# Two-half MLP with fused final norm: ordering of the sum-of-squares pass on the scalar engine

A Trainium2 kernel in raw Bass, reviewed for correctness before it was run.

## The reference

~~~python
import jax, jax.numpy as jnp
from jax import lax
import numpy as np
D_MODEL = 1024
BATCH = 1
SEQ = 2048
DEPTH = 1
DEC_BATCH = 8
DEC_SEQ = 4
PAST_LEN = 4096
PAGE_SIZE = 128
HEAD_DIM = 64
A_HEADS = 4
A_KV_HEADS = 2
A_WINDOW = 128
B_HEADS = 6
B_PATTERNS = ((128, 1), (512, 4), (2048, 16))
B_WINDOW_MAX = 2048
C_HEADS = 6
DECAY_LORA = 64
AAA_LORA = 64
GATE_LORA = 128
D_FF = 4 * D_MODEL
Q_BLOCK = 128
RMS_EPS = 1e-5
GN_EPS = 64e-5
A_Q = A_HEADS * HEAD_DIM
A_KV = A_KV_HEADS * HEAD_DIM
B_W = B_HEADS * HEAD_DIM
C_W = C_HEADS * HEAD_DIM
C_PROJ = 3 * C_W + DECAY_LORA + AAA_LORA + GATE_LORA
IN_COLS = A_Q + 2 * A_KV + 3 * B_W + C_PROJ
MIX_W = A_Q + B_W + C_W
IN_SPLITS = (A_Q, A_Q + A_KV, A_Q + 2 * A_KV, A_Q + 2 * A_KV + B_W,
             A_Q + 2 * A_KV + 2 * B_W, A_Q + 2 * A_KV + 3 * B_W)
C_SPLITS = (C_W, 2 * C_W, 3 * C_W, 3 * C_W + DECAY_LORA, 3 * C_W + DECAY_LORA + AAA_LORA)
kernel_name = 'hybrid_swa_sink_dilated_rwkv7_step'
def rmsnorm(x, g):
    xf = x.astype(jnp.float32)
    y = xf * lax.rsqrt(jnp.mean(xf * xf, axis=-1, keepdims=True) + RMS_EPS)
    return (y * g.astype(jnp.float32)).astype(x.dtype)
def banded_attn(q, k, v, n_past, window, sink=None):
    N, L, H, hd = q.shape
    G = k.shape[2]
    rep = H // G
    blk = L if L <= Q_BLOCK else Q_BLOCK
    nb = -(-L // blk)
    Lp = nb * blk
    front = window - n_past
    kv_pad = ((0, 0), (front, Lp - L), (0, 0), (0, 0))
    k = jnp.pad(k, kv_pad)
    v = jnp.pad(v, kv_pad)
    q = jnp.pad(q, ((0, 0), (0, Lp - L), (0, 0), (0, 0))).reshape(N, nb, blk, G, rep, hd)
    span = window + blk
    kidx = jnp.arange(nb)[:, None] * blk + jnp.arange(span)[None, :]
    kb = k[:, kidx]
    vb = v[:, kidx]
    s = jnp.einsum('nbqgrd,nbkgd->nbgrqk', q, kb).astype(jnp.float32) * (hd ** -0.5)
    dist = jnp.arange(blk)[:, None] + window - jnp.arange(span)[None, :]
    mask = ((dist >= 0) & (dist <= window))[None] & (kidx >= front)[:, None, :]
    s = jnp.where(mask[None, :, None, None], s, -jnp.inf)
    m = jnp.max(s, axis=-1)
    if sink is not None:
        sk = sink.astype(jnp.float32).reshape(1, 1, G, rep, 1)
        m = jnp.maximum(m, sk)
    p = jnp.exp(s - m[..., None])
    den = jnp.sum(p, axis=-1)
    if sink is not None:
        den = den + jnp.exp(sk - m)
    o = jnp.einsum('nbgrqk,nbkgd->nbqgrd', p.astype(v.dtype), vb).astype(jnp.float32)
    den_q = jnp.transpose(den, (0, 1, 4, 2, 3))
    o = (o / den_q[..., None]).reshape(N, Lp, H, hd)[:, :L]
    lse = (jnp.transpose(m, (0, 1, 4, 2, 3)) + jnp.log(den_q)).reshape(N, Lp, H)[:, :L]
    return o, lse
def merge_patterns(outs, lses):
    wts = jax.nn.softmax(jnp.stack(lses), axis=0)
    return jnp.sum(wts[..., None] * jnp.stack(outs), axis=0)
def dilated_prompt(q, k, v):
    N, S, H, hd = q.shape
    outs, lses = [], []
    for win, d in B_PATTERNS:
        Ls = S // d
        def to_classes(t):
            return t.reshape(N, Ls, d, H, hd).transpose(0, 2, 1, 3, 4).reshape(N * d, Ls, H, hd)
        o, lse = banded_attn(to_classes(q), to_classes(k), to_classes(v), 0, win // d)
        outs.append(o.reshape(N, d, Ls, H, hd).transpose(0, 2, 1, 3, 4).reshape(N, S, H, hd))
        lses.append(lse.reshape(N, d, Ls, H).transpose(0, 2, 1, 3).reshape(N, S, H))
    return merge_patterns(outs, lses)
def dilated_sample(q, k_all, v_all):
    N, L, H, hd = q.shape
    n_past = k_all.shape[1] - L
    outs, lses = [], []
    for win, d in B_PATTERNS:
        steps = jnp.arange(win // d + 1)
        idx = n_past + jnp.arange(L)[:, None] - steps[None, :] * d
        valid = idx >= 0
        idx = jnp.maximum(idx, 0)
        kg = k_all[:, idx]
        vg = v_all[:, idx]
        s = jnp.einsum('nlhd,nlkhd->nlhk', q, kg).astype(jnp.float32) * (hd ** -0.5)
        s = jnp.where(valid[None, :, None, :], s, -jnp.inf)
        m = jnp.max(s, axis=-1)
        p = jnp.exp(s - m[..., None])
        den = jnp.sum(p, axis=-1)
        o = jnp.einsum('nlhk,nlkhd->nlhd', p.astype(vg.dtype), vg).astype(jnp.float32) / den[..., None]
        outs.append(o)
        lses.append(m + jnp.log(den))
    return merge_patterns(outs, lses)
def wkv_scan(s0, r, w, k, v, kk, a):
    def step(S, inp):
        r_t, w_t, k_t, v_t, kk_t, a_t = inp
        sa = jnp.einsum('nhij,nhj->nhi', S, -kk_t)
        S = S * w_t[:, :, None, :] + sa[..., None] * (kk_t * a_t)[:, :, None, :] + v_t[..., None] * k_t[:, :, None, :]
        return S, jnp.einsum('nhij,nhj->nhi', S, r_t)
    xs = tuple(jnp.swapaxes(t, 0, 1) for t in (r, w, k, v, kk, a))
    s_fin, y = lax.scan(step, s0, xs)
    return jnp.swapaxes(y, 0, 1), s_fin
def rwkv_mixer(zc, z_before, s0, w):
    N, L, _ = zc.shape
    f32 = jnp.float32
    z_prev = jnp.concatenate([z_before[:, None, :].astype(zc.dtype), zc[:, :-1]], axis=1)
    zs = (zc + (z_prev - zc) * w['c_mu'].astype(zc.dtype)).astype(f32)
    r, k, v, zw, za, zg = jnp.split(zs, C_SPLITS, axis=-1)
    w_log = -jax.nn.softplus(-(w['c_w0'].astype(f32) + jnp.tanh(zw) @ w['c_w2'].astype(f32))) - 0.5
    decay = jnp.exp(-jnp.exp(w_log))
    a = jax.nn.sigmoid(w['c_a0'].astype(f32) + za @ w['c_a2'].astype(f32))
    g = jax.nn.sigmoid(zg) @ w['c_g2'].astype(f32)
    heads = lambda t: t.reshape(N, L, C_HEADS, HEAD_DIM)
    kk = heads(k * w['c_k_k'].astype(f32))
    kk = kk / jnp.maximum(jnp.sqrt(jnp.sum(kk * kk, axis=-1, keepdims=True)), 1e-12)
    k = k * (1.0 + (a - 1.0) * w['c_k_a'].astype(f32))
    rh, kh, vh, ah, dh = heads(r), heads(k), heads(v), heads(a), heads(decay)
    y, s_fin = wkv_scan(s0.astype(f32), rh, dh, kh, vh, kk, ah)
    mu = jnp.mean(y, axis=-1, keepdims=True)
    var = jnp.mean(jnp.square(y - mu), axis=-1, keepdims=True)
    ln_w = w['c_ln_w'].astype(f32).reshape(C_HEADS, HEAD_DIM)
    ln_b = w['c_ln_b'].astype(f32).reshape(C_HEADS, HEAD_DIM)
    y = (y - mu) * lax.rsqrt(var + GN_EPS) * ln_w + ln_b
    y = y + jnp.sum(rh * kh * w['c_r_k'].astype(f32), axis=-1, keepdims=True) * vh
    return y.reshape(N, L, C_W) * g, s_fin
def trunk_layer(x, w, past):
    N, L, _ = x.shape
    h = rmsnorm(x, w['norm1_g'])
    proj = jnp.einsum('nld,dc->nlc', h, w['w_in'])
    qa, ka, va, qb, kb, vb, zc = jnp.split(proj, IN_SPLITS, axis=-1)
    qa = qa.reshape(N, L, A_HEADS, HEAD_DIM)
    ka = ka.reshape(N, L, A_KV_HEADS, HEAD_DIM)
    va = va.reshape(N, L, A_KV_HEADS, HEAD_DIM)
    qb = qb.reshape(N, L, B_HEADS, HEAD_DIM)
    kb = kb.reshape(N, L, B_HEADS, HEAD_DIM)
    vb = vb.reshape(N, L, B_HEADS, HEAD_DIM)
    if past is None:
        oa, _ = banded_attn(qa, ka, va, 0, A_WINDOW, w['a_sink'])
        ob = dilated_prompt(qb, kb, vb)
        z_before = jnp.zeros((N, C_PROJ), zc.dtype)
        s0 = jnp.zeros((N, C_HEADS, HEAD_DIM, HEAD_DIM), jnp.float32)
    else:
        ca_k, ca_v, cb_k, cb_v, s0, z_before = past
        ka_all = jnp.concatenate([ca_k.astype(ka.dtype), ka], axis=1)
        va_all = jnp.concatenate([ca_v.astype(va.dtype), va], axis=1)
        oa, _ = banded_attn(qa, ka_all, va_all, ca_k.shape[1], A_WINDOW, w['a_sink'])
        kb_all = jnp.concatenate([cb_k.astype(kb.dtype), kb], axis=1)
        vb_all = jnp.concatenate([cb_v.astype(vb.dtype), vb], axis=1)
        ob = dilated_sample(qb, kb_all, vb_all)
    oc, s_fin = rwkv_mixer(zc, z_before, s0, w)
    mix = jnp.concatenate([oa.reshape(N, L, A_Q), ob.reshape(N, L, B_W), oc], axis=-1).astype(x.dtype)
    x = x + jnp.einsum('nlc,cd->nld', mix, w['w_out'])
    u = jnp.einsum('nld,df->nlf', rmsnorm(x, w['norm2_g']), w['mlp_up'])
    x = x + jnp.einsum('nlf,fd->nld', jnp.square(jax.nn.relu(u)), w['mlp_down'])
    if past is None:
        ra = min(A_WINDOW, L)
        rb = min(B_WINDOW_MAX, L)
        new = (ka[:, L - ra:], va[:, L - ra:], kb[:, L - rb:], vb[:, L - rb:], s_fin, zc[:, -1])
    else:
        new = (ka, va, kb, vb, s_fin, zc[:, -1])
    return x, new
def setup_inputs(seed: int = 0) -> dict:
    key = jax.random.key(seed)
    ks = jax.random.split(key, 32)
    f32 = jnp.float32
    nrm = lambda kk, shape, scale: jax.random.normal(kk, shape, f32) * scale
    pa = min(A_WINDOW, PAST_LEN)
    pb = min(B_WINDOW_MAX, PAST_LEN)
    return {
        'x_prompt': nrm(ks[0], (BATCH, SEQ, D_MODEL), 1.0),
        'x_sample': nrm(ks[1], (DEC_BATCH, DEC_SEQ, D_MODEL), 1.0),
        'cache_a_k': nrm(ks[2], (DEPTH, DEC_BATCH, pa, A_KV_HEADS, HEAD_DIM), 1.0),
        'cache_a_v': nrm(ks[3], (DEPTH, DEC_BATCH, pa, A_KV_HEADS, HEAD_DIM), 1.0),
        'cache_b_k': nrm(ks[4], (DEPTH, DEC_BATCH, pb, B_HEADS, HEAD_DIM), 1.0),
        'cache_b_v': nrm(ks[5], (DEPTH, DEC_BATCH, pb, B_HEADS, HEAD_DIM), 1.0),
        'state_c_wkv': nrm(ks[6], (DEPTH, DEC_BATCH, C_HEADS, HEAD_DIM, HEAD_DIM), 0.3),
        'state_c_shift': nrm(ks[7], (DEPTH, DEC_BATCH, C_PROJ), 1.0),
        'norm1_g': 1.0 + nrm(ks[8], (DEPTH, D_MODEL), 0.02),
        'norm2_g': 1.0 + nrm(ks[9], (DEPTH, D_MODEL), 0.02),
        'w_in': nrm(ks[10], (DEPTH, D_MODEL, IN_COLS), D_MODEL ** -0.5),
        'w_out': nrm(ks[11], (DEPTH, MIX_W, D_MODEL), MIX_W ** -0.5),
        'a_sink': nrm(ks[12], (DEPTH, A_HEADS), 0.5),
        'c_mu': jax.random.uniform(ks[13], (DEPTH, C_PROJ), f32),
        'c_w0': jax.random.uniform(ks[14], (DEPTH, C_W), f32, -4.0, 1.0),
        'c_w2': nrm(ks[15], (DEPTH, DECAY_LORA, C_W), 0.5 * DECAY_LORA ** -0.5),
        'c_a0': nrm(ks[16], (DEPTH, C_W), 0.5),
        'c_a2': nrm(ks[17], (DEPTH, AAA_LORA, C_W), 0.5 * AAA_LORA ** -0.5),
        'c_g2': nrm(ks[18], (DEPTH, GATE_LORA, C_W), GATE_LORA ** -0.5),
        'c_k_k': 0.85 + nrm(ks[19], (DEPTH, C_W), 0.05),
        'c_k_a': 1.0 + nrm(ks[20], (DEPTH, C_W), 0.05),
        'c_r_k': nrm(ks[21], (DEPTH, C_HEADS, HEAD_DIM), 0.1),
        'c_ln_w': 1.0 + nrm(ks[22], (DEPTH, C_W), 0.02),
        'c_ln_b': nrm(ks[23], (DEPTH, C_W), 0.02),
        'mlp_up': nrm(ks[24], (DEPTH, D_MODEL, D_FF), D_MODEL ** -0.5),
        'mlp_down': nrm(ks[25], (DEPTH, D_FF, D_MODEL), D_FF ** -0.5),
        'final_norm_g': 1.0 + nrm(ks[26], (D_MODEL,), 0.02),
    }
def reference(x_prompt, x_sample, cache_a_k, cache_a_v, cache_b_k, cache_b_v, state_c_wkv, state_c_shift,
              norm1_g, norm2_g, w_in, w_out, a_sink, c_mu, c_w0, c_w2, c_a0, c_a2, c_g2, c_k_k, c_k_a, c_r_k,
              c_ln_w, c_ln_b, mlp_up, mlp_down, final_norm_g):
    stacked = {'norm1_g': norm1_g, 'norm2_g': norm2_g, 'w_in': w_in, 'w_out': w_out, 'a_sink': a_sink,
               'c_mu': c_mu, 'c_w0': c_w0, 'c_w2': c_w2, 'c_a0': c_a0, 'c_a2': c_a2, 'c_g2': c_g2,
               'c_k_k': c_k_k, 'c_k_a': c_k_a, 'c_r_k': c_r_k, 'c_ln_w': c_ln_w, 'c_ln_b': c_ln_b,
               'mlp_up': mlp_up, 'mlp_down': mlp_down}
    yp, ys = x_prompt, x_sample
    p_new, s_new = [], []
    for l in range(DEPTH):
        w = {name: arr[l] for name, arr in stacked.items()}
        yp, st_p = trunk_layer(yp, w, None)
        ys, st_s = trunk_layer(ys, w, (cache_a_k[l], cache_a_v[l], cache_b_k[l], cache_b_v[l],
                                       state_c_wkv[l], state_c_shift[l]))
        p_new.append(st_p)
        s_new.append(st_s)
    p_a_k, p_a_v, p_b_k, p_b_v, p_c_wkv, p_c_shift = [jnp.stack(t) for t in zip(*p_new)]
    s_a_k, s_a_v, s_b_k, s_b_v, s_c_wkv, s_c_shift = [jnp.stack(t) for t in zip(*s_new)]
    y_prompt = rmsnorm(yp, final_norm_g)
    y_sample = rmsnorm(ys, final_norm_g)
    return (y_prompt, y_sample, p_a_k, p_a_v, p_b_k, p_b_v, p_c_wkv, p_c_shift,
            s_a_k, s_a_v, s_b_k, s_b_v, s_c_wkv, s_c_shift)
_drawn_inputs = setup_inputs
def setup_inputs(seed=0):
    import zlib
    import numpy as np
    out = dict(_drawn_inputs(seed))
    spreads = {}
    factors = {'norm2_g': 9.163,
     'a_sink': 158.173,
     'c_ln_w': 21.747,
     'c_ln_b': 21.556,
     'final_norm_g': 21.521,
     'cache_a_k': 2.698,
     'cache_b_k': 2.861,
     'c_r_k': 5.29}
    for name, (base, spread) in spreads.items():
        noise = np.random.default_rng([zlib.crc32(name.encode()), seed]).standard_normal(out[name].shape)
        drawn = base * np.exp(spread * noise) if base else spread * noise
        out[name] = __import__('jax').numpy.asarray(drawn.astype(out[name].dtype))
    for name, factor in factors.items():
        out[name] = (out[name] * factor).astype(out[name].dtype)
    return out
~~~

## The kernel before

This version failed with a data race:

~~~text
RaceCondition: Single-core race (core 0)
WRITE(m_uh) without proper synchronization with prior op WRITE(m_uh) which is Activation instruction #1013, but this WRITE is only synchronized with Activation instructions through #1012.
Prior Instruction I-24251 : ACT Activation wait:S[m_y_added]>=242 out=[dt.float32r@m_uh_set:[[4224, 128], [1, 1024]], dt.float32@m_stat_set:[[27, 128], [1, 1]]] in=[dt.float32@m_y_set:[[8192, 128], [1, 1024]], 0, 1, 0] func=ActivationFunctionType.Square  update:S[m_squared]++1
Current Instruction I-24253 : ACT Activation wait:S[m_y_added]>=244 out=[dt.float32r@m_uh_set:[[4224, 128], [1, 1024]], dt.float32@m_stat_set+1:[[27, 128], [1, 1]]] in=[dt.float32@m_y_set+1024:[[8192, 128], [1, 1024]], 0, 1, 0] func=ActivationFunctionType.Square  update:S[m_squared]++1
~~~

Parts that the change does not touch are left out, as marked.

~~~python
from collections import namedtuple
from contextlib import ExitStack
import numpy as np
import concourse.bass as bass
from concourse import mybir
F32 = mybir.dt.float32
F32R = mybir.dt.float32r
ACT = mybir.ActivationFunctionType
ALU = mybir.AluOpType
AX = mybir.AxisListType
P = 128
D = 1024
KC = D // P
SEQ, NB, NQ = 2048, 8, 4
NS = NB * NQ
T = SEQ + NS
TG = 416
NG = T // TG
HD = 64
FMB = 20
ZC0 = 9
NV = 512
EPS = 1e-5
class Scope:
    def __init__(self, nc, ctx, outer):
        self.nc, self.ctx, self.outer = nc, ctx, outer
    def sb(self, name, shape, dt=F32):
        return self.ctx.enter_context(self.nc.sbuf_tensor(name, shape, dt))
    def ps(self, name, shape):
        return self.ctx.enter_context(self.nc.psum_tensor(name, shape, F32))
    def sem(self, name):
        handle = self.outer.enter_context(self.nc.semaphore(name))
# ... lines 33 to 44 left out
def project(nc, outer, xT, g1, ones, w_fm, w_v, projT, vtok):
    with ExitStack() as ctx:
# ... lines 47 to 59 left out
        with ExitStack() as start:
            xs = [start.enter_context(nc.sbuf_tensor(f"p1_xs{i}", [P, KH, TG], F32)) for i in range(NX)]
            part = start.enter_context(nc.sbuf_tensor("p1_part", [P, TG], F32))
# ... lines 63 to 72 left out
        w_in = [s.sem(f"p1_w_in{i}") for i in range(2)]
        squared = s.sem("p1_squared")
        halved = s.sem("p1_halved")
        folded = s.sem("p1_folded")
# ... lines 77 to 90 left out
        NT = SEQ // P + 1
# ... lines 92 to 94 left out
        VP = KC * NV // (KC * P)
# ... lines 96 to 213 left out
        def _(act):
# ... lines 215 to 227 left out
            def square(gi):
                for h in (2 * gi, 2 * gi + 1):
                    act.wait_ge(h_low, (h + 1) * KH)
                    act.activation(xs[h % NX][:, :, :], xs[h % NX][:, :, :], ACT.Square).then_inc(squared, 1)
            def root(gi):
                act.wait_ge(summed, gi + 1)
# ... lines 234 to 332 left out
        def _(pool):
            for gi in range(NG):
                for h, out in ((2 * gi, rs[:, cols(gi)]), (2 * gi + 1, part[:, :])):
                    x = xs[h % NX]
                    pool.wait_ge(squared, h + 1)
                    pool.tensor_tensor(x[:, 0:2, :], x[:, 0:2, :], x[:, 2:4, :], ALU.add).then_inc(halved, 1)
                    pool.wait_ge(halved, h + 1)
# ... lines 340 to 342 left out
TQ = SEQ // P
SCALE = HD ** -0.5
A_PAIRS, B_PAIRS = 2, 3
PAIRS = A_PAIRS + B_PAIRS
QB = [0, 1, 3, 4, 5]
KB = [2, 2, 6, 7, 8]
LAG = 2
NCL = 4
CQ = P // NCL
CK = SEQ // NCL
def prompt_attention(nc, outer, projT, vtok, mask_w, mask_0, sinks, ident, mixT):
    tiles = [(u, t) for u in range(PAIRS) for t in range(TQ)]
    NM = len(tiles)
# ... lines 356 to 370 left out
    NSUP = NM // NCL
    with ExitStack() as ctx:
# ... lines 373 to 379 left out
        NMO = 3
# ... lines 381 to 388 left out
        RW, PW = 4, 6
        row = [s.sb(f"p2_row{i}", [P, 1 + CK + 2 * P]) for i in range(RW)]
        prob = [s.sb(f"p2_prob{i}", [P, 1 + CK + 2 * P]) for i in range(PW)]
        DW = 8
        diag = s.sb("p2_diag", [P, DW, P])
        NPN = 3
# ... lines 395 to 400 left out
        NSB = 4
# ... lines 402 to 798 left out
NKC = 896
NKB = NKC + NQ
NTB = NKC // P
A_WIN = 128
NKA = A_WIN + NQ + 1
def sample_attention(nc, outer, projT, vtok, kbT, vb, kaT, va, mask_b, mask_a, sink_a, ident, mixT):
    RB, RA = 6 * NQ, 4 * NQ
    NBUF = 3
# ... lines 807 to 1029 left out
def sample_masks():
# ... lines 1031 to 1034 left out
    return (np.tile(mb, (6, 1)).astype(np.float32),
            np.ascontiguousarray(np.broadcast_to(np.tile(ma, (4, 1))[:, None, :], (4 * NQ, NB, NKA - 1))).astype(np.float32))
NP3 = 3
NZ = 11
GN_EPS = 64e-5
DECAY = float(np.exp(-0.5))
# ... lines 1041 to 1056 left out
def rwkv(nc, outer, tag, sample, src, shift0, state0, cst, wts, mixT, col0, state_out):
    nb, nq = (NB, NQ) if sample else (1, 256)
    W = nb * nq
    C = NS if sample else 64
# ... lines 1061 to 1064 left out
    U = nc_ * NP3
# ... lines 1066 to 1069 left out
    with ExitStack() as ctx:
# ... lines 1071 to 1077 left out
        NPAR = 1 if sample else 2
# ... lines 1079 to 1111 left out
        GA = s.sb(n_("GA"), [P, 2, nc_, NP3, 2, C])
        GB = s.sb(n_("GB"), [P, 2, nc_, NP3, 2, C])
# ... lines 1114 to 1116 left out
        ML = s.sb(n_("ML"), [P, len(levels), U, C])
# ... lines 1118 to 1130 left out
        V = Steps(s.sem(n_("vector_step")))
        S = Steps(s.sem(n_("scalar_step")))
        E = Steps(s.sem(n_("tensor_step")))
        G = Steps(s.sem(n_("pool_step")))
# ... lines 1135 to 1147 left out
        LL = len(levels)
        PIECES = 10
# ... lines 1150 to 1173 left out
        def tensor_walk(e):
            W_ = lambda st, name, seg: st.wait(e, name, seg)
# ... lines 1176 to 1362 left out
        def scalar_walk(e):
            W_ = lambda st, name, seg: st.wait(e, name, seg)
# ... lines 1365 to 1441 left out
        def vector_walk(e):
            W_ = lambda st, name, seg: st.wait(e, name, seg)
# ... lines 1444 to 1546 left out
            def levels_of(seg, g, between, after):
                G_ = seg * ngr + g
# ... lines 1549 to 1615 left out
        def pool_walk(e):
            W_ = lambda st, name, seg: st.wait(e, name, seg)
# ... lines 1618 to 1637 left out
            def levels_of(seg, g, between, after):
                G_ = seg * ngr + g
# ... lines 1640 to 1752 left out
def out_project(nc, outer, mixT, xtok, w_o, g2, ident, x2, h2T):
    NT = SEQ // P + 1
    tiles = [(P * i, P) for i in range(SEQ // P)] + [(SEQ, NS)]
    with ExitStack() as ctx:
        s = Scope(nc, ctx, outer)
        WP = 2
# ... lines 1759 to 1921 left out
FFB = 32
SUP = 2
NSUP = FFB // SUP
# ... lines 1925 to 1933 left out
def mlp(nc, outer, h2T, x2, w_up, w_dn, fg, sel, y_out):
    W = SEQ // 2 + NS
    NT, ND, NR = SEQ // 2 // P, 4, 3
    NU = 2 * NT
# ... lines 1938 to 1943 left out
    with ExitStack() as ctx:
# ... lines 1945 to 1986 left out
        u_low = s.sem(n_("u_low"))
        u_tail = s.sem(n_("u_tail"))
        down_done = s.sem(n_("down_done"))
        y_added = s.sem(n_("y_added"))
        tail_done = s.sem(n_("tail_done"))
        tail_out = s.sem(n_("tail_out"))
        squared = s.sem(n_("squared"))
        rooted = s.sem(n_("rooted"))
        inverted = s.sem(n_("inverted"))
        normed = s.sem(n_("normed"))
        out_st = [s.sem(n_(f"out_st{i}")) for i in range(NT)]
        tail_st = s.sem(n_("tail_st"))
        block = ctx.enter_context(nc.Block())
        first, second = halves
        width = lambda H: sum(n for _, n in H.groups)
        finals = [0, 1, 2, 3, NT, 4, 5, 6, 7]
        ys = lambda a: sq[0:NS].rearrange("p a b -> p (a b)") if a == NT else y[:, a, :]
        rows = lambda a: NS if a == NT else P
        @block.sync
        def _(sp):
            def load_h(H, k):
                n = H.index * KC + k
                if n >= NR:
                    sp.wait_ge(h_low, n - NR + 1)
                w = width(H)
                sp.dma_start(hr[n % NR][:, 0:w], h2T[k, :, H.c0:H.c0 + w]).then_inc(h_in[n % NR], 16)
            def load_up(n, m, j):
                sp.wait_ge(wu_low, n - 1)
                sp.dma_start(wur[:, j], w_up[m]).then_inc(wu_in[j], 16)
            def load_down(n, m, j, tail=None):
                sp.wait_ge(wd_low, n - 1)
                if tail is not None:
                    sp.wait_ge(down_done, turns(second, tail) + 1)
                sp.dma_start(wdr[:, j], w_dn[m]).then_inc(wd_in[j], 16)
            sp.dma_start(wur[:, 0], w_up[0]).then_inc(wu_in[0], 16)
            for k in range(NR):
                load_h(first, k)
            sp.dma_start(wur[:, 1], w_up[1]).then_inc(wu_in[1], 16)
            for k in range(NR, KC):
                load_h(first, k)
            for j in range(2):
                sp.dma_start(wdr[:, j], w_dn[j]).then_inc(wd_in[j], 16)
            for a in range(NT):
                sp.dma_start(y[:, a, :], x2[P * a:P * a + P, :]).then_inc(y_in, 16)
            sp.dma_start(fgb[:, :], fg).then_inc(fg_in, 16)
            sp.dma_start(pick[:, :, :], sel).then_inc(fg_in, 16)
            for h in range(2):
                sp.dma_start(yt[64 * h:64 * h + NS, :], x2[SEQ:T, h * 512:(h + 1) * 512]).then_inc(tail_in, 16)
            with sp.Fori(0, FFB // 2 - 1) as i:
                for j in range(2):
                    load_up(2 * i + j + 2, 2 * i + j + 2, j)
                for j in range(2):
                    load_down(2 * i + j + 2, 2 * i + j + 2, j)
            for k in range(NR):
                load_h(second, k)
            for j in range(2):
                load_up(FFB + j, j, j)
            for k in range(NR, KC):
                load_h(second, k)
            for j in range(2):
                load_down(FFB + j, j, j)
            for j in range(2):
                load_up(FFB + 2 + j, 2 + j, j)
            for a in range(NT):
                sp.wait_ge(normed, a + 1)
                sp.dma_start(y_out[P * a:P * a + P, :], y[:, a, :]).then_inc(out_st[a], 16)
            for a in range(NT):
                sp.wait_ge(out_st[a], 16)
                sp.dma_start(y[:, a, :], x2[second.c0 + P * a:second.c0 + P * a + P, :]).then_inc(y_in, 16)
            for j in range(2):
                load_down(FFB + 2 + j, 2 + j, j, 0)
            with sp.Fori(1, FFB // 2 - 1) as i:
                for j in range(2):
                    load_up(FFB + 2 * i + j + 2, 2 * i + j + 2, j)
                for j in range(2):
                    load_down(FFB + 2 * i + j + 2, 2 * i + j + 2, j, i)
            for n, a in enumerate(finals):
                sp.wait_ge(normed, NT + n + 1)
                if a == NT:
                    sp.dma_start(y_out[SEQ:T, :], ys(a)).then_inc(tail_st, 16)
                else:
                    r0 = second.c0 + P * a
                    sp.dma_start(y_out[r0:r0 + P, :], y[:, a, :]).then_inc(out_st[a], 16)
            sp.wait_ge(tail_st, 16)
            for a in range(NT):
                sp.wait_ge(out_st[a], 32)
        def passes(pe, out, wh, wl, mh, ml, first, last):
            pe.matmul(out, wh, mh, start=first, stop=False)
            pe.matmul(out, wh, ml, start=False, stop=False)
            return pe.matmul(out, wl, mh, start=False, stop=last)
        @block.tensor
        def _(pe):
            def up(H, sup, start):
                ng = len(H.groups)
                for j in range(SUP):
                    pe.wait_ge(wu_low, blocks(H, sup, j) + 1)
                    for g, (g0, n) in enumerate(H.groups):
                        if start and j == 0 and H.index:
                            pe.wait_ge(relued, H.unit0)
                        elif not (start and j == 0):
                            pe.wait_ge(relued, units(H, sup, j) - ng + g + 1)
                        for k in range(KC):
                            if start and j == 0 and g == 0:
                                pe.wait_ge(h_low, H.index * KC + k + 1)
                            mm = passes(pe, ub[g][:, 0:n], wuh[:, j, k, :], wul[:, j, k, :],
                                        hh[:, k, g0:g0 + n], hl[:, k, g0:g0 + n], k == 0, k == KC - 1)
                        mm.then_inc(up_done, 1)
            def collect():
                pe.wait_ge(y_added, turns(second, NSUP - 1) + 1)
                pe.wait_ge(relued, units(second, NSUP))
                pe.wait_ge(fg_in, 32)
                for h in range(2):
                    mm = pe.matmul(ub[h][0:NS, :], pick[:, h, :], yt[:, :], start=True, stop=True)
                mm.then_inc(tail_done, 1)
            def down(H, sup, par, start, end=False):
                pe.wait_ge(u_low, units(H, sup, SUP))
                pe.wait_ge(wd_low, blocks(H, sup, SUP))
                t0 = turns(H, sup)
                if H.tail:
                    if not start:
                        pe.wait_ge(y_added, t0 - per(H) + 1)
                    pe.wait_ge(u_tail, (sup + 1) * SUP)
                    for h in range(2):
                        for j in range(SUP):
                            q = 2 * h + j
                            mm = pe.matmul(tb[NS * q:NS * (q + 1), :], ut[:, par, j, :], wdr[:, j, h * 512:(h + 1) * 512],
                                           start=True, stop=True, tile_position=(0, NS * q))
                    mm.then_inc(down_done, 1)
                for a in range(NT):
                    for h in range(2):
                        b = 2 * a + h
                        if b >= ND:
                            pe.wait_ge(y_added, t0 + H.tail + b - ND + 1)
                        elif not (start and H.index == 0):
                            pe.wait_ge(y_added, t0 + b - ND + 1)
                        for j in range(SUP):
                            mm = passes(pe, db[b % ND][:, :], uh[:, par, j, P * a:P * a + P], ul[:, par, j, P * a:P * a + P],
                                        wdh[:, j, h * 512:(h + 1) * 512], wdl[:, j, h * 512:(h + 1) * 512],
                                        j == 0, j == SUP - 1)
                        mm.then_inc(down_done, 1)
                    if end and a == 2:
                        collect()
            for H in halves:
                def body(sup, par=None):
                    start = par is None and sup == 0
                    par = sup % 2 if par is None else par
                    up(H, sup, start)
                    if not start:
                        down(H, sup - 1, 1 - par, isinstance(sup, int) and sup == 1)
                super_loop(pe, body)
                down(H, NSUP - 1, (NSUP - 1) % 2, False, H.index == 1)
        @block.scalar
        def _(act):
            def high_h(H, k):
                n = H.index * KC + k
                act.wait_ge(h_in[n % NR], 16 * (n // NR + 1))
                if H.index:
                    act.wait_ge(up_done, H.unit0)
                act.activation(hh[:, k, 0:width(H)], hr[n % NR][:, 0:width(H)], ACT.Copy).then_inc(h_high, 1)
            def high_up(H, sup, j, free):
                act.wait_ge(wu_in[j], (H.block0 // SUP + sup + 1) * 16)
                if free is not None:
                    act.wait_ge(up_done, free)
                act.activation(wuh[:, j], wur[:, j], ACT.Copy).then_inc(wu_high, 1)
            def high_u(H, sup, j, par, start):
                ng = len(H.groups)
                for g, (g0, n) in enumerate(H.groups):
                    q = (j * ng + g) % 2
                    done = units(H, sup, j) + g
                    act.wait_ge(up_done, done + 1)
                    if not (start and H.index == 0 and j * ng + g < 2):
                        act.wait_ge(u_sq, done - 1)
                    act.activation(r[:, q, 0:n], ub[g][:, 0:n], ACT.Relu).then_inc(relued, 1)
                    act.wait_ge(relued, done + 1)
                    act.activation(uh[:, par, j, g0:g0 + n], r[:, q, 0:n], ACT.Square).then_inc(u_high, 1)
            def body_of(H):
                def body(sup, par=None):
                    start = par is None and sup == 0
                    last = par is None and sup == NSUP - 1
                    par = sup % 2 if par is None else par
                    if not (start and H.index):
                        high_up(H, sup, 1, None if start else units(H, sup))
                    if not (isinstance(sup, int) and sup < 2):
                        act.wait_ge(down_done, turns(H, sup) - per(H))
                    elif H.index:
                        act.wait_ge(down_done, H.turn0 - (NU if sup == 0 else 0))
                    high_u(H, sup, 0, par, start)
                    if not last:
                        high_up(H, sup + 1, 0, units(H, sup, 1))
                    elif H.index == 0:
                        high_up(second, 0, 0, units(H, sup, 1))
                    high_u(H, sup, 1, par, False)
                    if not (start and H.index == 0):
                        act.wait_ge(down_done, turns(H, sup))
                    for j in range(SUP):
                        act.wait_ge(wd_in[j], (H.block0 // SUP + sup + 1) * 16)
                        act.activation(wdh[:, j], wdr[:, j], ACT.Copy).then_inc(wd_high, 1)
                return body
            def square(a, n):
                m = rows(a)
                junk = uh[0:m, 0, :, :].rearrange("p a b -> p (a b)")[:, 0:D]
                act.activation(junk, ys(a)[0:m], ACT.Square, accum_out=st[0:m, 0, a:a + 1]).then_inc(squared, 1)
            high_up(first, 0, 0, None)
            for k in range(KC):
                high_h(first, k)
            body = body_of(first)
            def body_first(sup, par=None):
                if par is None and sup == NSUP - 1:
                    high_up(first, sup, 1, units(first, sup))
                    act.wait_ge(down_done, turns(first, sup) - NU)
                    high_u(first, sup, 0, 1, False)
                    high_up(second, 0, 0, units(first, sup, 1))
                    high_u(first, sup, 1, 1, False)
                    for k in range(KC):
                        high_h(second, k)
                    act.wait_ge(down_done, turns(first, sup))
                    for j in range(SUP):
                        act.wait_ge(wd_in[j], (sup + 1) * 16)
                        act.activation(wdh[:, j], wdr[:, j], ACT.Copy).then_inc(wd_high, 1)
                else:
                    body(sup, par)
            super_loop(act, body_first)
            high_up(second, 0, 1, units(first, NSUP))
            act.wait_ge(eps_set, 1)
            for a in range(NT):
                act.wait_ge(y_added, turns(first, NSUP - 1) + 2 * a + 2)
                square(a, a)
            act.wait_ge(squared, NT)
            act.activation(st[:, 1, 0:NT], st[:, 0, 0:NT], ACT.Sqrt, bias=eps[:, 0:1], scale=1.0 / D).then_inc(rooted, 1)
            super_loop(act, body_of(second))
            for n, a in enumerate(finals):
                m = rows(a)
                if a == NT:
                    act.wait_ge(tail_out, 1)
                else:
                    act.wait_ge(y_added, turns(second, NSUP - 1) + 1 + 2 * a + 2)
                act.wait_ge(inverted, 1)
                square(a, NT + n)
                act.wait_ge(squared, NT + n + 1)
                act.activation(st[0:m, 1, a:a + 1], st[0:m, 0, a:a + 1], ACT.Sqrt,
                               bias=eps[0:m, 0:1], scale=1.0 / D).then_inc(rooted, 1)
        @block.vector
        def _(dve):
            def low_h(H, k):
                n = H.index * KC + k
                w = width(H)
                dve.wait_ge(h_high, n + 1)
                dve.tensor_tensor(hl[:, k, 0:w], hr[n % NR][:, 0:w], hh[:, k, 0:w].bitcast(F32), ALU.subtract).then_inc(h_low, 1)
            def low_up(H, sup, j):
                dve.wait_ge(wu_high, blocks(H, sup, j) + 1)
                dve.tensor_tensor(wul[:, j], wur[:, j], wuh[:, j].bitcast(F32), ALU.subtract).then_inc(wu_low, 1)
            def low_down(H, sup):
                for j in range(SUP):
                    dve.wait_ge(wd_high, blocks(H, sup, j) + 1)
                    dve.tensor_tensor(wdl[:, j], wdr[:, j], wdh[:, j].bitcast(F32), ALU.subtract).then_inc(wd_low, 1)
            def low_u(H, sup, j, par, start):
                ng = len(H.groups)
                for g, (g0, n) in enumerate(H.groups):
                    q = (j * ng + g) % 2
                    done = units(H, sup, j) + g
                    dve.wait_ge(relued, done + 1)
                    if not (start and H.index == 0 and j * ng + g < 2):
                        dve.wait_ge(u_low, done - 1)
                    dve.tensor_tensor(sq[:, q, 0:n], r[:, q, 0:n], r[:, q, 0:n], ALU.mult).then_inc(u_sq, 1)
                    if H.tail and g == ng - 1:
                        rt = r[:, q, n - NS:n]
                        dve.tensor_tensor(ut[:, par, j, :], rt, rt, ALU.mult).then_inc(u_tail, 1)
                    dve.wait_ge(u_sq, done + 1)
                    dve.wait_ge(u_high, done + 1)
                    dve.tensor_tensor(ul[:, par, j, g0:g0 + n], sq[:, q, 0:n], uh[:, par, j, g0:g0 + n].bitcast(F32),
                                      ALU.subtract).then_inc(u_low, 1)
            def normalise(a, n):
                m = rows(a)
                dve.wait_ge(rooted, n + 2)
                dve.reciprocal(st[0:m, 2, a:a + 1], st[0:m, 1, a:a + 1]).then_inc(inverted, 1)
                dve.wait_ge(inverted, n + 2)
                dve.scalar_tensor_tensor(out=ys(a)[0:m], in0=ys(a)[0:m], scalar=st[0:m, 2, a:a + 1], in1=fgb[0:m, :],
                                         op0=ALU.mult, op1=ALU.mult).then_inc(normed, 1)
            def add_down(H, sup, start, each=None):
                t0 = turns(H, sup)
                if start:
                    dve.wait_ge(y_in, 16 * NT * (H.index + 1))
                if H.tail:
                    if start:
                        dve.wait_ge(tail_in, 32)
                    dve.wait_ge(down_done, t0 + 1)
                    if not start:
                        dve.wait_ge(y_added, t0 - per(H) + 1)
                    dve.tensor_tensor(yt[:, :], yt[:, :], tb[:, :], ALU.add).then_inc(y_added, 1)
                for a in range(NT):
                    for h in range(2):
                        b = t0 + H.tail + 2 * a + h
                        dve.wait_ge(down_done, b + 1)
                        yh = y[:, a, h * 512:(h + 1) * 512]
                        if not start:
                            dve.wait_ge(y_added, b - per(H) + 1)
                        dve.tensor_tensor(yh, yh, db[(2 * a + h) % ND][:, :], ALU.add).then_inc(y_added, 1)
                    if each:
                        each(a)
            def body_of(H):
                def body(sup, par=None):
                    start = par is None and sup == 0
                    last = par is None and sup == NSUP - 1
                    par = sup % 2 if par is None else par
                    if not (start and H.index):
                        low_up(H, sup, 1)
                    low_u(H, sup, 0, par, start)
                    if not last:
                        low_up(H, sup + 1, 0)
                    elif H.index == 0:
                        low_up(second, 0, 0)
                    low_u(H, sup, 1, par, False)
                    if not start:
                        each = (lambda a: low_h(second, a)) if last and H.index == 0 else None
                        add_down(H, sup - 1, isinstance(sup, int) and sup == 1, each)
                    low_down(H, sup)
                return body
            dve.memset(eps[:, :], EPS).then_inc(eps_set, 1)
            for q in (1, 3):
                dve.memset(yt[NS * q:NS * (q + 1), :], 0.0)
            low_up(first, 0, 0)
            for k in range(KC):
                low_h(first, k)
            dve.wait_ge(fg_in, 32)
            super_loop(dve, body_of(first))
            low_up(second, 0, 1)
            add_down(first, NSUP - 1, False)
            dve.wait_ge(rooted, 1)
            dve.reciprocal(st[:, 2, 0:NT], st[:, 1, 0:NT]).then_inc(inverted, 1)
            dve.wait_ge(inverted, 1)
            for a in range(NT):
                dve.scalar_tensor_tensor(out=y[:, a, :], in0=y[:, a, :], scalar=st[:, 2, a:a + 1], in1=fgb[:, :],
                                         op0=ALU.mult, op1=ALU.mult).then_inc(normed, 1)
            super_loop(dve, body_of(second))
            def finish(a):
                if a == 3:
                    dve.wait_ge(tail_done, 1)
                    for h in range(2):
                        mm = dve.tensor_copy(sq[0:NS, h, :], ub[h][0:NS, :])
                    mm.then_inc(tail_out, 1)
                if a >= 2:
                    normalise(finals[a - 2], a - 2)
            add_down(second, NSUP - 1, False, finish)
            for n in range(NT - 2, NT + 1):
                normalise(finals[n], n)
def decoder_trunk(nc, A):
    mixT = nc.dram_tensor("mixT", (KC, P, T), F32).ap()
    x2 = nc.dram_tensor("x2", (T, D), F32).ap()
    h2T = nc.dram_tensor("h2T", (KC, P, T), F32).ap()
    cst = {k[4:]: v for k, v in A.items() if k.startswith("cst_")}
    wts = {"w2": A["lora"], "g2": A["c_g2"]}
    with Era(nc) as outer:
        project(nc, outer, A["xT"], A["g1"], A["cst_ones"], A["w_fm"], A["w_v"], A["projT"], A["vtok"])
        prompt_attention(nc, outer, A["projT"], A["vtok"], A["cst_mask_w"], A["cst_mask_0"], A["sinks"],
                         A["cst_ident"], mixT)
        sample_attention(nc, outer, A["projT"], A["vtok"], A["kbT"], A["vb"], A["kaT"], A["va"], A["cst_mask_b"],
                         A["cst_mask_a"], A["sink_a"], A["cst_ident"], mixT)
        outer.clear()
    with Era(nc) as outer:
        zc, mixC = A["projT"][ZC0:FMB], mixT[PAIRS:KC]
        rwkv(nc, outer, "cp", False, zc, None, None, cst, wts, mixC, 0, A["state_p"])
        rwkv(nc, outer, "cs", True, zc, A["shift0"], A["state0"], cst, wts, mixC, SEQ, A["state_s"])
        out_project(nc, outer, mixT, A["x"], A["w_o"], A["g2"], A["cst_ident"], x2, h2T)
        mlp(nc, outer, h2T, x2, A["w_up"], A["w_dn"], A["fg"], A["cst_sel"], A["y"])
def kernel(**inputs):
    import concourse.bacc as bacc
    from concourse.bass_utils import run_bass_kernel_spmd as run
    I = {k: np.asarray(v) for k, v in inputs.items()}
    nc = bacc.Bacc("TRN2", target_bir_lowering=False, num_devices=1)
    arrays, A = {}, {}
    def give(name, a):
        a = np.ascontiguousarray(a)
        arrays[name] = a
        A[name] = nc.dram_tensor(name, a.shape, mybir.dt.from_np(a.dtype), kind="ExternalInput").ap()
    cols = lambda a, n: a.reshape(n, P).T
    x = np.concatenate([I["x_prompt"][0], I["x_sample"].reshape(NS, D)], 0)
    give("x", x)
    give("xT", x.T.reshape(KC, P, T).transpose(1, 0, 2))
    give("g1", cols(I["norm1_g"][0], KC))
    give("g2", cols(I["norm2_g"][0], KC))
    give("fg", np.broadcast_to(I["final_norm_g"][None], (P, D)))
    w_in = I["w_in"][0].reshape(KC, P, 24, P)
    v_blocks = [3, 10, 11, 12]
    give("w_fm", w_in[:, :, [b for b in range(24) if b not in v_blocks]].transpose(2, 1, 0, 3))
    give("w_v", w_in[:, :, v_blocks].transpose(1, 0, 2, 3).reshape(P, KC, NV))
    give("w_o", I["w_out"][0].reshape(KC, P, D).transpose(1, 0, 2))
    give("w_up", I["mlp_up"][0].reshape(KC, P, FFB, P).transpose(2, 1, 0, 3))
    give("w_dn", I["mlp_down"][0].reshape(FFB, P, D))
    give("sinks", np.broadcast_to(I["a_sink"], (P, 4)))
    give("sink_a", np.broadcast_to(np.repeat(I["a_sink"][0], NQ)[:, None, None], (4 * NQ, NB, 1)))
    give("lora", np.concatenate([I["c_w2"][0], I["c_a2"][0]], 0))
    give("c_g2", I["c_g2"][0])
    give("cst_par", np.concatenate([cols(I["c_mu"][0], NZ)] + [cols(I[k][0].reshape(-1), NP3) for k in
                                   ("c_w0", "c_a0", "c_k_k", "c_k_a", "c_ln_w", "c_ln_b", "c_r_k")], 1))
    order = sample_order()
    kb = I["cache_b_k"][0][:, order[:NKC]].reshape(NB, NKC, B_PAIRS, P)
    give("kbT", kb.transpose(0, 3, 2, 1))
    give("vb", I["cache_b_v"][0][:, order[:NKC]].reshape(NB, NTB, P, 384).transpose(0, 2, 1, 3))
    give("kaT", I["cache_a_k"][0].reshape(NB, A_WIN, P).transpose(2, 0, 1))
    give("va", I["cache_a_v"][0].reshape(NB, A_WIN, P).transpose(1, 0, 2))
    give("shift0", I["state_c_shift"][0].reshape(NB, NZ, P).transpose(2, 1, 0)[..., None])
# ... lines 2388 to 2396 left out
    for name, shape in (("y", (T, D)), ("projT", (FMB, P, T)), ("vtok", (T, NV)), ("state_p", (P, NP3, 1, HD)),
                        ("state_s", (P, NP3, NB, HD))):
        A[name] = nc.dram_tensor("out_" + name, shape, F32, kind="ExternalOutput").ap()
# ... lines 2400 to 2418 left out
~~~

## The change

The MLP runs the tokens in two halves with three-pass float32r matmuls, adds the down projection into `y` and finishes with the final RMS norm. The scalar engine computes each row's sum of squares with `accum_out` and sends the elementwise result to a scratch view of `uh`, which is idle at that point. All these passes share that scratch, so each now waits on `squared` for the previous one before it writes. The wait uses the running count `n`, which goes on from the first half's eight tiles into the nine final ones.

~~~diff
--- before.py
+++ after.py
@@ -2183,8 +2183,10 @@
                         act.activation(wdh[:, j], wdr[:, j], ACT.Copy).then_inc(wd_high, 1)
                 return body
             def square(a, n):
                 m = rows(a)
+                if n:
+                    act.wait_ge(squared, n)
                 junk = uh[0:m, 0, :, :].rearrange("p a b -> p (a b)")[:, 0:D]
                 act.activation(junk, ys(a)[0:m], ACT.Square, accum_out=st[0:m, 0, a:a + 1]).then_inc(squared, 1)
             high_up(first, 0, 0, None)
             for k in range(KC):
~~~

## The check

The check is the build for the chip, then a run in the instruction-level simulator with its race detector on. The run must end, and the outputs must be finite and agree with the reference within bounds. The ways it can end:

A. it passes
B. a data race: two accesses to the same memory (SBUF, PSUM or DRAM) that nothing orders, a PSUM bank conflict among them
C. a semaphore race: a wait that different increments can meet, or an increment or clear that is not ordered with a wait and can change what the wait sees
D. deadlock or hang: instructions wait on each other for ever, whether the build finds the cycle, the simulator stops, or the run times out
E. NaN or inf turns up in an output or on the way
F. wrong values: finite, but they differ from the reference by more than the check allows
G. a read of memory that was never written or still holds another tile's data, or an access out of bounds
H. the build refuses the kernel: no space, an operand or instruction that the hardware rules do not allow, or a check of the builder such as low-precision accumulation
I. the chip stops the program with an error

## The review, before the run

**The edit.** `squared` is incremented only by `square`. In the first half, call `a` waits for `a` after `a` increments. In the finals, `square(a, NT + n)` waits for `8 + n`, which the preceding `act.wait_ge(squared, NT + n + 1)` has already met. No wait can starve. The reported pair, y_added 242 against 244, is now ordered by squared >= 1.

**Scratch `uh[:, 0]`.** Earlier PE and DVE readers belong to superblock 14. They are covered by y_added >= 240 + 2a + 2 in the first half and by `turns(second, NSUP - 1) + 1 + 2 * a + 2` in the finals. The second half's first `high_u` write follows `act.wait_ge(squared, NT)`. Safe.

**`st`, `y`, `sq`.**
- Rewriting `st[:, 0]` and `st[:, 1]` is guarded by inverted >= 1.
- Rewriting `st[:, 2]` is ordered through normed, the stores, the reloads and y_in >= 256.
- `rooted` is 1 and then n + 2; `inverted` follows the same count. Safe.
- `sq` as the tail row buffer follows tail_done, and PE reached that after its u_low waits. Safe.

**PSUM.** `db` reuse waits for the add four units back, also across the halves. `tb` waits for the previous superblock's tail add. `collect` waits for all Relus before it writes `ub`. Safe.

**Progress.** `load_down(..., tail)` holds SP until the previous superblock's tail matmul. PE reaches that matmul after `up(sup)`, which needs nothing that SP still holds. `finish` normalises two tiles behind the adds. No cycle found.

**`r` in the second half: least trust.** A width of 1056 needs at least three groups of at most 512 columns, so ng = 3, and `q = (j * ng + g) % 2` alternates. Number the units of a superblock 0 to 5, relative to its base. Unit 2 (j=0, g=2) is the tail group and uses r[:, 0]. Unit 4 (j=1, g=1) uses r[:, 0] again.

On DVE, unit 2 issues, in order:
1. the `sq` multiply, `.then_inc(u_sq, 1)`, bringing u_sq to 3;
2. the tail multiply `dve.tensor_tensor(ut[:, par, j, :], rt, rt, ALU.mult).then_inc(u_tail, 1)`, which reads `r[:, q, n - NS:n]`;
3. the `ul` subtract.

ACT's Relu for unit 4 overwrites r[:, 0, 0:n] after `act.wait_ge(u_sq, done - 1)`, which is u_sq >= 3. That proves step 1 only. Step 2 still reads those columns and signals only `u_tail`, on which ACT never waits.

Other chains into that Relu do not help:
- up_done for unit 4 carries PE's knowledge of wu_low for block (sup, 1), which DVE produced before unit 0, and of relued, which is ACT's own.
- PE waits on u_low and u_tail in `down(sup)`, which it runs only after `up(sup + 1)`.
- wu_in for the next block depends on an older wu_low.

So the write is ordered with DVE only through the instruction just before the read. The first half has no tail, so the earlier run never exercised this before it stopped. The detector judged the earlier scratch writes by exactly such "synchronized through" counts, so it should object at the second half's superblock 0. The actual timing may still leave the values right.

ACT's own reuse of `r` is ordered: the Square of unit done-2 precedes the Relu of done-1, for which ACT waits on `relued`.

**Numerics and shapes.** The tail rows use fp32 matmuls into four 32-partition quadrants, and `pick` sums them. `yt` rows 32–63 and 96–127 are zeroed. `accum_out` over 1024 columns with scale 1/D and bias EPS matches the reference norm. Nothing suspicious.

Chances: A 22%, B 66%, C 2%, D 3%, E 1%, F 3%, G 1%, H 1%, I 1%.

Forecast: B.

## The result

The version failed with a data race.

~~~text
RaceCondition: Single-core race (core 0)
WRITE(m_r) without proper synchronization with prior op READ(m_r) which is DVE instruction #2507, but this WRITE is only synchronized with DVE instructions through #2506.
Prior Instruction I-25388 : DVE TensorTensor out=[dt.float32@m_ut_set:[[128, 128], [1, 32]]] in=[dt.float32@m_r_set+320:[[1024, 128], [1, 32]], dt.float32@m_r_set+320:[[1024, 128], [1, 32]]] op=AluOpType.mult  update:S[m_u_tail]++1
Current Instruction I-24301 : ACT Activation wait:S[m_u_sq]>=67 out=[dt.float32@m_r_set:[[1024, 128], [1, 352]]] in=[dt.float32@m_ub1_set:[[512, 128], [1, 352]], 0, 1, 0] func=ActivationFunctionType.Relu  update:S[m_relued]++1
~~~

## The repair

A later version passed the same check. Against the failing version:

~~~diff
--- before.py
+++ after.py
@@ -2243,22 +2243,22 @@
                     dve.tensor_tensor(wdl[:, j], wdr[:, j], wdh[:, j].bitcast(F32), ALU.subtract).then_inc(wd_low, 1)
             def low_u(H, sup, j, par, start):
                 ng = len(H.groups)
                 for g, (g0, n) in enumerate(H.groups):
                     q = (j * ng + g) % 2
                     done = units(H, sup, j) + g
                     dve.wait_ge(relued, done + 1)
                     if not (start and H.index == 0 and j * ng + g < 2):
                         dve.wait_ge(u_low, done - 1)
-                    dve.tensor_tensor(sq[:, q, 0:n], r[:, q, 0:n], r[:, q, 0:n], ALU.mult).then_inc(u_sq, 1)
                     if H.tail and g == ng - 1:
                         rt = r[:, q, n - NS:n]
                         dve.tensor_tensor(ut[:, par, j, :], rt, rt, ALU.mult).then_inc(u_tail, 1)
+                    dve.tensor_tensor(sq[:, q, 0:n], r[:, q, 0:n], r[:, q, 0:n], ALU.mult).then_inc(u_sq, 1)
                     dve.wait_ge(u_sq, done + 1)
                     dve.wait_ge(u_high, done + 1)
                     dve.tensor_tensor(ul[:, par, j, g0:g0 + n], sq[:, q, 0:n], uh[:, par, j, g0:g0 + n].bitcast(F32),
                                       ALU.subtract).then_inc(u_low, 1)
             def normalise(a, n):
                 m = rows(a)
                 dve.wait_ge(rooted, n + 2)
                 dve.reciprocal(st[0:m, 2, a:a + 1], st[0:m, 1, a:a + 1]).then_inc(inverted, 1)
                 dve.wait_ge(inverted, n + 2)
~~~

## Which parts matter

Each of these was run through the same check:

- only the part of the repair at lines 2252 to 2252 (from `dve.tensor_tensor(sq[:, q, 0:n], r[:, q, 0:n], r[:, q, 0:n], ALU.mult)`) of the failing version: deadlocked ("DeadlockException: Deadlock detected! / simulate(): machine quiescent with 7 timeline(s) still parked — deadlock: /   core 0 I-20606: parked on SemWait { wait: SyncWait { sync_type: semaphore, id: 247, ant_name: Some("m_wd_low"), wait_mode: sem_ge_reg, wait_value: None, wait_reg: Some("SP_tmp_20587") }, receive_overhead_ns: 0 }")
- only the part of the repair at lines 2256 to 2256 (from `dve.wait_ge(u_sq, done + 1)`) of the failing version: failed with a data race ("RaceCondition: Single-core race (core 0) / WRITE(m_sq) without proper synchronization with prior op WRITE(m_sq) which is DVE instruction #2037, but this WRITE is only synchronized with DVE instructions through #2035. / Prior Instruction I-24693 : DVE TensorTensor wait:S[m_relued]>=1 out=[dt.float32@m_sq_set:[[1024, 128], [1, 512]]] in=[dt.float32@m_r_set:[[1024, 128], [1, 512]], dt.float32@m_r_set:[[1024, 128], [1, 512]]] op=AluOpType.mult  update:S[m_u_sq]++1")

## Why

The fault is the order of two reads of `r` in `low_u`, a function the edit did not touch. For the tail group, DVE issues `dve.tensor_tensor(sq[:, q, 0:n], r[:, q, 0:n], r[:, q, 0:n], ALU.mult).then_inc(u_sq, 1)`. Next comes `dve.tensor_tensor(ut[:, par, j, :], rt, rt, ALU.mult).then_inc(u_tail, 1)`, where `rt = r[:, q, n - NS:n]`.

ACT frees a slot of `r` for reuse with `act.wait_ge(u_sq, done - 1)` in `high_u`. That wait covers the first read only. ACT never waits on `u_tail`, and no other chain in the code covers the second read.

The numbers in the message fit. The Relu waits for `S[m_u_sq]>=67`, so its `done` is 68. The first half counts 32 blocks of two 512-column groups, or 64 units. The second half has 1056 columns in three groups of 352, as the printed widths show. Unit 68 is therefore relative unit 4: superblock 0, j=1, g=1. It reads `m_ub1_set` and writes `r[:, 0]`, since (3+1) % 2 = 0.

Unit 66 is j=0, g=2, the tail group, and it also uses `r[:, 0]`. Its `sq` multiply brings `u_sq` to 67, so it is DVE #2506. The tail multiply follows as #2507 and reads 32 columns from offset 320, that is 352 − 32. The Relu writes columns 0 to 351. Hence "this WRITE is only synchronized with DVE instructions through #2506".

The edit did its work as far as this run shows. The first-half squares come before the second half in ACT's code, and the run went past them without the `m_uh` report. Only then could it reach the first unit with a tail.

The repair is one move: the `sq` multiply now comes after the tail block. Each multiply keeps its own increment, and no wait changes. `u_sq` reaching 67 now comes from the later of the two readers, so ACT's existing wait covers both. This cures the missing order; it does not merely quiet the check.

The two listed parts are the two halves of that move.

- **Deletion alone.** This leaves `u_sq` without any increment. In `body`, `dve.wait_ge(u_sq, done + 1)` inside `low_u` stands before `low_down(H, sup)`, which raises `wd_low`. By the code DVE stops at the first unit. SP then waits for DVE at `sp.wait_ge(wd_low, n - 1)`, the one parked wait that is printed.
- **Insertion alone.** This issues the multiply twice per unit. The printed race is a second write of `m_sq` against the first unit's multiply. The second instruction is not printed. By the code it is the duplicate, which has no wait on its twin.

Neither partial run reached the `r` race, so neither says anything about it beyond showing that the halves need each other. An added ACT wait on `u_tail` would be another way to order the read; not run.

## On a chip

The order is really missing, so a late DVE could read the new unit's values into `ut` and spoil the sample rows; the Trainium skill's page "Trainium Architecture — The Big Picture" calls unsynchronised access by independent engines to the same memory a real hazard. No chip run is shown, and the timing may hide it: the short DVE read is next in its queue, while ACT also needs unit 68's matmuls and starts its write at column 0.

## The review in hindsight

The review forecast B and named the exact pair. The deciding step was to list DVE's instructions for the tail group in issue order and ask which one `u_sq` proves: "That proves step 1 only. Step 2 still reads those columns and signals only `u_tail`, on which ACT never waits."

It also closed the other possible chains through `up_done`, `wu_in` and PE's later `down` before concluding. It placed the failure at relative units 2 and 4 of the second half's superblock 0. The printed `S[m_u_sq]>=67` and offset 320 confirm this.

It judged the edit itself sound, and the run agrees as far as it went, since it got beyond the first half's squares. No real flaw shows in the part that decided the outcome.

## What to carry to other kernels

When a buffer is released by a semaphore, list every reader on that engine in issue order and check that the increment sits on the last of them or on a later compute instruction of that engine. A second, narrower read placed after the signalling one, such as a tail slice, is not covered by that increment. After a race is fixed, look at the code the stopped run never reached, especially branches that only a later phase takes. Here, moving the signalling instruction behind the last reader on the in-order vector engine passed the check without any new wait; check first that the engine in question finishes its instructions in issue order.
